# Feed-forward blocks with stick-breaking and sliding-window attention, residuals and normalisation

A Trainium2 kernel in Tile, and a series of changes to it. Each change is traced through the code, then its result is given.

The kernel runs a 256-token, 1024-wide residual stream `hN` through feed-forward blocks, a stick-breaking attention, a sliding-window attention with sinks, and a final norm. Python code first lists tasks for PE, ACT, DVE, POOL and SP, each with the buffer keys it reads and writes. `Plan.order` then emits a task only when its count of open dependencies, `left`, has come to 0, and the build derives the semaphores from the accesses. PSUM is one tile cut into eight banks of 512 fp32 columns, and many SBUF tiles come from small groups of reusable slots. In `heads`, each call handles two query heads in a pair of banks `z`: masked scores, a softmax into `e`, transposes back into `z`, copies into `w`, and `av` into `ob[0]`.

## The inputs

The reference program's inputs, by name, type and shape:

~~~text
x: float32 [1, 256, 1024]
ffn1_norm: float32 [2, 1024]
ffn1_w_in: float32 [2, 1024, 5632]
ffn1_w_out: float32 [2, 2816, 1024]
mix_norm: float32 [2, 1024]
ffn2_norm: float32 [2, 1024]
ffn2_w_in: float32 [2, 1024, 5632]
ffn2_w_out: float32 [2, 2816, 1024]
sb_w_qkv: float32 [1, 1024, 3072]
sb_w_o: float32 [1, 1024, 1024]
kv_norm: float32 [1024]
kv_w: float32 [1024, 512]
swa_w_q: float32 [1, 1024, 1024]
swa_sinks: float32 [1, 16]
swa_w_o: float32 [1, 1024, 1024]
final_norm: float32 [1024]
~~~

## The kernel

This version passes the check below. Parts that the changes do not touch are left out, as marked.

~~~python
from collections import deque
from contextlib import ExitStack
import heapq
import concourse.bass as bass
import concourse.tile as tile
from concourse import bass_utils, mybir
from concourse.masks import make_identity
from concourse._compat import with_exitstack
F32 = mybir.dt.float32
F32R = mybir.dt.float32r
BF16 = mybir.dt.bfloat16
AF = mybir.ActivationFunctionType
ALU = mybir.AluOpType
AX = mybir.AxisListType
P = 128
D = 1024
KD = D // P
NT = 2
S = NT * P
DFF = 2816
HD = 64
H = 16
KVH = 4
EPS = 1e-6
NEG = -1.0e30
BLOCKS = ("p", "h", "s", "s", "s", "s")
LEAD = 7000.0
LOADS = 30000.0
SUMS = 14000.0
PAIRS = 5
RAWS = 5
PIECES = 2
ADDING = 170.0
PLAIN = 330.0
BY_DMA = False
DMA3 = True
FSUMS = 5000.0
TM = 1000.0
BOOST = 10000.0
SB_ORDER = (("p", 0), ("s", 0), ("p", 1), ("v",), ("o", 0), ("s", 1), ("p", 2), ("o", 1), ("s", 2), ("p", 3), ("o", 2), ("s", 3), ("o", 3))
WARM = 14
NEWACC = False
QROT = False
ZQ = {(1, 0): 6}
SPLIT_O = True
QORD = (("q", 0, 0), ("q", 0, 1), ("h", 0, 0), ("q", 2, 0), ("q", 1, 0), ("h", 0, 1), ("q", 1, 1), ("h", 1, 0), ("h", 1, 1), ("q", 2, 1), ("h", 2, 0), ("h", 2, 1), ("q", 3, 0), ("q", 3, 1), ("h", 3, 0), ("h", 3, 1))
OORD = [(0, range(6), (0, 1)), (1, range(6), (1,)), (0, range(6, 8), (0, 1)), (1, range(6, 8), (1,)), (1, range(8), (0,))]
HEAD = 700.0
class Task:
    __slots__ = ("eng", "dur", "fn", "prio", "deps", "outs", "left", "ready", "start", "end", "seq", "lat")
    def __init__(self, eng, dur, fn, prio, seq, lat):
        self.lat = lat
        self.eng, self.dur, self.fn, self.prio, self.seq = eng, dur, fn, prio, seq
        self.deps, self.outs = set(), []
        self.ready, self.start, self.end = 0.0, None, None
LAT = {"PE": 230.0, "ACT": 190.0, "DVE": 180.0, "POOL": 200.0, "SP": 2000.0}
class Buf:
    def __init__(self, make, base=()):
        self.make, self.base, self.ap_, self.all = make, list(base), None, []
        self.w, self.r = {}, {}
        self.slot = None
        self.by_halves = False
    @property
    def ap(self):
        if self.ap_ is None:
            self.ap_ = self.make()
        return self.ap_
class Plan:
    def __init__(self):
        self.tasks, self.pos = [], 0.0
# ... lines 71 to 93 left out
    def order(self):
# ... lines 95 to 101 left out
        for t in self.tasks:
            if t.left == 0:
                heapq.heappush(wait[t.eng], (t.ready, t.seq, t))
        done = []
        while True:
            best = None
            for e in LAT:
# ... lines 109 to 127 left out
            for o in t.outs:
                lat = t.lat if t.lat is not None else 0.0 if o.eng == e and e != "SP" else LAT[e]
                o.ready = max(o.ready, t.end + lat)
                o.left -= 1
                if o.left == 0:
                    heapq.heappush(wait[o.eng], (o.ready, o.seq, o))
        assert len(done) == len(self.tasks)
        return done
def act(n, ap=False):
    return 0.833 * n + 100 + (60 if ap else 0)
def dve(n):
    return n / 0.96 + 70
def dve2(n):
    return (n / 2 + 130) / 0.96
def mmr(n):
    return n / 2.4 + 13.4
# ... lines 144 to 150 left out
):
    nc = tc.nc
    PE, ACT, DVE, POOL = nc.tensor, nc.scalar, nc.vector, nc.gpsimd
    ctx.enter_context(tc.manual_schedule(engines={getattr(mybir.EngineType, e) for e in ("PE", "Activation", "DVE", "Pool", "SP")}))
    pool = ctx.enter_context(tc.tile_pool(name="sbuf", bufs=1))
    psum = ctx.enter_context(tc.tile_pool(name="psum", bufs=1, space=bass.MemoryType.PSUM))
    plan = Plan()
    T = plan.add
    def fixed(shape, dt, name):
        t = pool.tile(shape, dt, name=name)
        return Buf(lambda: t)
    class Slots:
        def __init__(self, tag, n, size):
            self.tag, self.size = tag, size
            self.free_ = deque((i, ()) for i in range(n))
        def get(self, shape, dt, name):
            i, base = self.free_.popleft()
            b = Buf(lambda: pool.tile(shape, dt, name=name, tag=f"{self.tag}{i}", bufs=1), base)
            b.slot = (self, i)
            return b
        def put(self, *bufs):
            for b in bufs:
                assert b.slot[0] is self
                self.free_.append((b.slot[1], b.all))
    RAW, WP, A4 = Slots("raw", RAWS, 8), Slots("w", 2 * PAIRS, 8), Slots("a", 4, 4)
    STG, S8, G4 = Slots("stg", 6, 3), Slots("s", 2, 8), Slots("g", 2, 4)
    xT = Buf(lambda: pool.tile([P, KD, 2, S], F32R, name="xT"))
# ... lines 178 to 180 left out
    ps_all = psum.tile([P, 8, 512], F32, name="ps")
    banks = [Buf(lambda i=i: ps_all[:, i, :]) for i in range(8)]
    small = pool.tile([P, 192], F32, name="small")
    used = [0]
    def tiny(n):
        c = used[0]
        used[0] += n
        return Buf(lambda: small[:, c:c + n])
    def ts(t):
        return slice(t * P, (t + 1) * P)
    def half(j):
        return slice(512 * j, 512 * j + 512)
    def mm(ps, lhsT, rhs, start, stop):
        PE.matmul(ps, lhsT=lhsT, rhs=rhs, start=start, stop=stop, skip_group_check=True)
    def B(*bs):
        return [(b, 0) for b in bs]
    def dense(dur, *a, **kw):
        t = T("PE", dur, *a, **kw)
        plan.pos += dur
        return t
    consts = Buf(lambda: None)
    K0 = [(consts, 0)]
    ident = pool.tile([P, P], F32, name="ident")
    identb = pool.tile([P, P], BF16, name="identb")
    mhalf = pool.tile([P, 1], F32, name="mhalf")
    warm = pool.tile([P, 1], BF16, name="warm")
    one = pool.tile([P, 1], F32, name="one")
    nones = pool.tile([P, P], F32R, name="nones")
    ntri = pool.tile([P, P], F32R, name="ntri")
    mask_sb = pool.tile([P, P], BF16, name="mask_sb")
    mask_pre = pool.tile([P, 3 * P], BF16, name="mask_pre")
    mask_win = pool.tile([P, 3 * P], BF16, name="mask_win")
    sinks, nsinks = fixed([P, H], F32, "sinks"), fixed([P, H], F32, "nsinks")
    rp = fixed([P, NT, 4, HD], F32, "rp")
    def warm_up(n):
        for i in range(n):
            mm(ps_all[:, 5, 0:S], warm.to_broadcast([P, P]), warm.to_broadcast([P, S]), True, True)
# ... lines 218 to 221 left out
    def make_consts():
        make_identity(nc, ident)
    T("POOL", 900, make_consts, w=[(consts, "id")], prio=-8e5)
    T("DVE", 200, lambda: DVE.memset(mhalf, -0.5), w=[(consts, "mhalf")], prio=-8e5)
    def others():
        DVE.tensor_copy(out=identb, in_=ident)
        DVE.memset(onesf.ap, -1.0)
        DVE.tensor_copy(out=nones, in_=onesf.ap)
# ... lines 230 to 243 left out
    def before_scores():
        DVE.memset(mask_pre, 0.0)
        for i in (0, 2):
            DVE.tensor_copy(out=mask_pre[:, i * P:(i + 1) * P], in_=mask_sb)
    T("DVE", 600, before_scores, r=[(consts, "msb")], w=[(consts, "mpre")], prio=60000)
    triangle("mw2", 0, 1, NEG, mask_win[:, 2 * P:3 * P], 60000)
    ID, IDB, TRI = [(consts, "id")], K0, [(consts, "ntri"), (consts, 0)]
    MSB = [(consts, "msb"), (consts, 0)]
    MWIN = [(consts, f"mw{i}") for i in range(3)] + K0
    def dma(src, dst, nbytes, w, prio, r=()):
        T("SP", nbytes / (300.0 if prio < -8e5 else PLAIN), lambda: nc.sync.dma_start(out=dst(), in_=src), r=r, w=w, prio=prio)
    marks = []
    def gain(vec):
        g = G4.get([P, D], F32, "gain")
        dma(vec.unsqueeze(0).to_broadcast([P, D]), lambda: g.ap, P * D * 4, B(g), plan.pos - 25000, marks)
        return g
# ... lines 260 to 271 left out
    def flat(buf):
        return buf.ap.rearrange("p a b -> p (a b)")
# ... lines 274 to 289 left out
    def weight(parts, a, b, cut=2, keep=False):
        raw = load(parts, a, b, cut)
        w = split(raw)
        RAW.put(raw)
        return w
    def by_k(w):
        return w.rearrange("(k p) n -> p k n", p=P)
# ... lines 297 to 301 left out
        def run():
            r_h, r_l = hi.ap[:, kk, cols_], lo.ap[:, kk, cols_]
            mm(bank.ap, sh(), r_h, first, False)
            mm(bank.ap, sl(), r_h, False, False)
            mm(bank.ap, sh(), r_l, False, last)
        dense(3 * mmr(512), run, r=[(hi, piece), (lo, piece)] + keys, w=B(bank))
    def of_x(t, k):
        return ((lambda: xh.ap[:, k, ts(t)], lambda: xl.ap[:, k, ts(t)]), [(xh, (t, k // 4)), (xl, (t, k // 4))])
    def at(h, l, t, k, keys):
        return ((lambda: h.ap[:, k, ts(t)], lambda: l.ap[:, k, ts(t)]), keys)
    def four(bank, w, xs, first, last):
        for kk in range(4):
            step(bank, w, kk, xs(kk), first and kk == 0, last and kk == 3)
    def quarters(b):
        return b.ap.rearrange("p (a b) -> p a b", a=4)
    def two(ap):
        return ap.rearrange("p (i q) -> p i q", i=2)
    def transposes(bank, srcs, r, prio=None):
        def run():
            for i, s in enumerate(srcs()):
                PE.transpose(out=bank.ap[:, i * P:(i + 1) * P], in_=s, identity=ident)
        T("PE", 436, run, r=list(r) + ID, w=B(bank), prio=prio)
    def part_to(bank, hi, lo, n, src=None):
        src = src or (lambda: bank.ap[:, 0:n])
        T("ACT", act(n), lambda: ACT.copy(out=hi[2](), in_=src()), r=B(bank), w=[hi[0:2]])
        T("DVE", dve(n), lambda: DVE.tensor_sub(out=lo[2](), in0=src(), in1=hi[2]().bitcast(F32)),
          r=B(bank) + [hi[0:2]], w=[lo[0:2]])
    def copy_act(dst, src, n, r, w, scale=None, prio=None):
        T("ACT", act(n), lambda: ACT.copy(out=dst(), in_=src()) if scale is None else ACT.mul(out=dst(), in_=src(), mul=scale),
          r=r, w=w, prio=prio)
    sq = fixed([P, 512], BF16, "sq")
    stat = {}
    def root(t, then=None):
# ... lines 335 to 340 left out
        def mean():
            DVE.scalar_tensor_tensor(out=base.ap, in0=ssq.ap[:, 0:1], scalar=EPS, in1=ssq.ap[:, 1:2], op0=ALU.add, op1=ALU.add)
        def power():
            POOL.tensor_tensor(out=rstd.ap, in0=base.ap, in1=mhalf, op=ALU.pow)
        R = [(ssq, 0), (ssq, 1), (consts, "mhalf")]
        if then:
            dur, fn, r, w = then
            def run():
                mean()
                power()
                fn(rstd)
# ... lines 352 to 356 left out
    def normed(t, rstd, g, pair, dh, dl, js=(0, 1)):
        for j in js:
            G = [(g, j if g.by_halves else 0)]
            xs = STG.get([P, 512], F32, "xs")
            def scaled(rstd, j=j, xs=xs):
                DVE.scalar_tensor_tensor(out=xs.ap, in0=hN.ap[:, t, half(j)], scalar=rstd.ap, in1=g.ap[:, half(j)], op0=ALU.mult, op1=ALU.mult)
# ... lines 363 to 371 left out
    def add_residual(t, pair, scale):
        for j in range(2):
            T("DVE", dve(512), lambda j=j: DVE.scalar_tensor_tensor(
                out=hN.ap[:, t, half(j)], in0=pair[j].ap, scalar=scale, in1=hN.ap[:, t, half(j)], op0=ALU.mult, op1=ALU.add),
                r=B(pair[j]), w=[(hN, (t, j))])
    def operand_sums(accs):
        SH, SL = S8.get([P, 4, 4, P], F32R, "S_h"), S8.get([P, 4, 4, P], F32R, "S_l")
        a = [[accs[t][j] for j in range(2)] for t in range(NT)]
        s = [STG.get([P, 512], F32, f"s{i}") for i in range(2)]
        def put(i, b):
            T("ACT", act(512), lambda: ACT.copy(out=SH.ap[:, i].rearrange("p a b -> p (a b)"), in_=b.ap), r=B(b), w=[(SH, i)])
            T("DVE", dve(512), lambda: DVE.tensor_sub(out=SL.ap[:, i].rearrange("p a b -> p (a b)"), in0=b.ap,
                                                      in1=SH.ap[:, i].rearrange("p a b -> p (a b)").bitcast(F32)),
              r=B(b) + [(SH, i)], w=[(SL, i)])
        def less(dst, x_, y_, sign):
            T("DVE", dve(512), lambda: DVE.scalar_tensor_tensor(out=dst.ap, in0=x_.ap, scalar=sign, in1=y_.ap, op0=ALU.mult,
                                                                op1=ALU.subtract), r=B(x_, y_), w=B(dst))
# ... lines 389 to 399 left out
    def of_sums(SH, SL, i):
        return lambda kk: ((lambda: SH.ap[:, i, kk], lambda: SL.ap[:, i, kk]), [(SH, i), (SL, i)])
# ... lines 402 to 408 left out
    def fetch(dst, src):
        T("POOL", 1500, lambda: nc.gpsimd.dma_start(out=dst.ap, in_=src, accum_op=ALU.add), w=[(dst, 0), (dst, 1)],
          prio=plan.pos - LOADS, lat=500.0)
        T("SP", P * 2048 * 4 / ADDING, lambda: None, w=[(dst, 0), (dst, 1)], prio=plan.pos - LOADS)
    def product(bank, raw, xs, first, last, at=0.0):
        w = split(raw)
        for kk in range(4):
            step(bank, w, kk, xs(kk), first and kk == 0, last and kk == 3)
        WP.put(*w)
    def ffn(w_in, w_out, acc, rest, finish, kv=None, blocks=BLOCKS, first=False, ending=False):
# ... lines 419 to 422 left out
        SH = SL = None
# ... lines 424 to 430 left out
        def make_sums():
            nonlocal SH, SL
            SH, SL = operand_sums(accs)
        def of_s(i):
            return of_sums(SH, SL, i)
        def col(h, i, c, n=512):
            return wi[:, 4 * i:4 * i + 4, h * DFF + c:h * DFF + c + n]
        def silu(dst, src, r, w, n=512):
            T("ACT", act(n), lambda: ACT.activation(out=dst(), in_=src(), func=AF.Silu), r=r + [(consts, "tbl")], w=w)
        def mul(dst, a_, b_, r, w, n=512):
            T("DVE", dve(n), lambda: DVE.tensor_mul(out=dst(), in0=a_(), in1=b_()), r=r, w=w, lat=LAT["DVE"] + TM)
# ... lines 442 to 444 left out
            def run():
                for i in range(nk):
                    PE.transpose(out=tr.ap[:, i * P:(i + 1) * P], in_=m.ap[:, i * P:(i + 1) * P], identity=ident)
# ... lines 448 to 451 left out
        def new_a():
            return A4.get([P, 4, S], F32R, "aT_h"), A4.get([P, 4, S], F32R, "aT_l")
# ... lines 454 to 457 left out
            def get(ws, h, i):
                if ws[i] is None:
                    ws[i] = weight([(slice(0, 512), col(h, i, c))], 4, 512, cut_[0])
                return ws[i]
            def gate(t, i, bank):
                four(bank, get(gw, 0, i), lambda kk: of_x(t, 4 * i + kk), i == 0, i == 1)
            def up(t, i, bank):
                four(bank, get(uw, 1, i), lambda kk: of_x(t, 4 * i + kk), i == 0, i == 1)
            def after_gate(t, bank):
                ms[t] = m = STG.get([P, 512], F32, "m")
                silu(lambda: m.ap, lambda: bank.ap, B(bank), B(m))
            def after_up(t, bank):
                m = ms[t]
                mul(lambda: m.ap, lambda: m.ap, lambda: bank.ap, B(bank), B(m))
                turn(m, t, aT)
            def bank_():
                ring.append(ring.pop(0))
                return ring[-1]
# ... lines 476 to 523 left out
            def stage(src, name):
                s = STG.get([P, 512], F32, name)
                T("ACT", act(512), lambda: ACT.copy(out=s.ap, in_=src.ap), r=B(src), w=B(s))
                return s
            def plus(s, bank):
                T("DVE", dve(512), lambda: DVE.tensor_add(out=s.ap, in0=s.ap, in1=bank.ap), r=B(bank), w=B(s))
            def mul_less(dst, a_, b_, r, w):
                T("DVE", dve(512), lambda: DVE.scalar_tensor_tensor(out=dst(), in0=b_(), scalar=-1.0, in1=a_(), op0=ALU.mult, op1=ALU.mult),
                  r=r, w=w, lat=LAT["DVE"] + TM)
# ... lines 533 to 570 left out
        def of_a(aT, t, kk):
            return ((lambda: aT[0].ap[:, kk, ts(t)], lambda: aT[1].ap[:, kk, ts(t)]), [(aT[0], t), (aT[1], t)])
        def out_w(n, i):
            k = cols_[n] // P + 2 * i
            return weight([(slice(0, D), wo[:, k:k + 2, :])], 2, D)
# ... lines 576 to 581 left out
                    def run(now=now, cols=slice(512 * j + 256 * c, 512 * j + 256 * c + 256)):
                        mm(bank.ap[:, now], sh(), hi.ap[:, kk, cols], False, False)
                        mm(bank.ap[:, now], sl(), hi.ap[:, kk, cols], False, False)
                        mm(bank.ap[:, now], sh(), lo.ap[:, kk, cols], False, True)
# ... lines 586 to 632 left out
    def twice(m):
        return m.unsqueeze(1).to_broadcast([P, 2, P])
    def out_proj(w_o, oh, ol, accs, finish, order, key):
        wo = by_k(w_o)
        ws = {}
        left = {}
        for t, ks, js in order:
            for k in ks:
                if k // 2 not in ws:
                    ws[k // 2] = weight([(slice(0, D), wo[:, k // 2 * 2:k // 2 * 2 + 2, :])], 2, D)
                w = ws[k // 2]
# ... lines 644 to 652 left out
    def stick_breaking(w_qkv, w_o, p0, others_, finish):
# ... lines 654 to 657 left out
        wv = by_k(w_qkv)
        v = WP.get([P, NT, D], F32, "v")
        qk = WP.get([P, 2, 2, 2, S], F32, "qk")
        T("ACT", 1300, lambda: ACT.preload_act_table_set("natural_log_exp_and_others"), w=[(consts, "tbl")])
        def bank_():
            ring.append(ring.pop(0))
            return ring[-1]
        def v_cols(j, i):
            return wv[:, 4 * i:4 * i + 4, 2 * D + 512 * j:2 * D + 512 * j + 512]
        def v_at(t, j):
            return lambda: v.ap[:, t, half(j)]
        def v_less(t, j, bank):
            T("DVE", dve(512), lambda: DVE.tensor_sub(out=v_at(t, j)(), in0=v_at(t, j)(), in1=bank.ap), r=B(bank), w=[(v, (t, j))])
        va = banks[others_[2][1]]
        def values_first():
            r11, r21 = [load([(slice(0, 512), v_cols(0, i))], 4, 512) for i in range(2)]
            product(va, r11, lambda kk: of_x(0, kk), True, False)
            copy_act(v_at(0, 0), lambda: va.ap, 512, B(va), [(v, (0, 0))])
            product(ob, r21, lambda kk: of_x(0, 4 + kk), True, True)
            RAW.put(r21)
            T("DVE", dve(512), lambda: DVE.tensor_add(out=v_at(0, 0)(), in0=v_at(0, 0)(), in1=ob.ap), r=B(ob), w=[(v, (0, 0))])
            return r11
        def values_rest(r11, SH, SL):
            r12, r22 = [load([(slice(0, 512), v_cols(1, i))], 4, 512) for i in range(2)]
            xs = lambda i: of_sums(SH, SL, i)
            fetch(r11, v_cols(1, 0))
            product(ob, r11, xs(0), True, False)
            copy_act(v_at(1, 1), lambda: ob.ap, 512, B(ob), [(v, (1, 1))], -1.0)
            add(r11, r22)
            fetch(r12, v_cols(1, 1))
            product(ob, r22, xs(3), False, True)
            RAW.put(r22)
            product(va, r11, xs(1), False, False)
            fetch(r11, v_cols(0, 1))
            copy_act(v_at(0, 1), lambda: va.ap, 512, B(va), [(v, (0, 1))], -1.0)
            v_less(0, 1, ob)
            product(va, r12, xs(2), False, False)
            RAW.put(r12)
            v_less(1, 1, va)
            product(va, r11, lambda kk: of_x(1, 4 + kk), False, True)
            RAW.put(r11)
            copy_act(v_at(1, 0), lambda: va.ap, 512, B(va), [(v, (1, 0))])
            S8.put(SH, SL)
        held = {}
        def scores_of(g):
            both = [(2 * g + i, zp[(2 * g + i) % 2]) for i in range(2)]
            q_, k_ = [(lambda s: (lambda: qk.ap[:, g % 2, s]))(s) for s in range(2)]
            if g:
                for n, z in both:
                    T("ACT", act(768), lambda n=n: ACT.copy(out=zflat[n % 2][:, :, 0:384], in_=mask_pre.unsqueeze(1).to_broadcast([P, 2, 384])),
                      r=[(consts, "mpre")], w=B(*z))
            def scores():
                if g == 0:
                    for n, z in both:
                        for par in range(2):
                            mm(two(z[par].ap)[:, :, 0:P], identb, twice(mask_sb), True, False)
                for i, (n, z) in enumerate(both):
                    for t in range(NT):
                        for par in range(2):
                            rs = slice(par * HD, (par + 1) * HD)
                            mm(z[par].ap[:, t * S:S + t * P], k_()[rs, i, ts(t)], q_()[rs, i, t * P:S], False, False)
            T("PE", 1550 if g else 2000, scores, r=[(qk, (g % 2, s, i)) for s in range(2) for i in range(2)] + MSB, w=B(*both[0][1], *both[1][1]))
            for i, (n, z) in enumerate(both):
                weights_of(n, z)
        def weights_of(n, z):
# ... lines 723 to 725 left out
            for par in range(2):
                T("ACT", act(384), lambda par=par: ACT.activation(out=es[par](), in_=zs[par](), func=AF.Abs), r=B(z[par]), w=[(e, par)])
            E = [(e, 0), (e, 1)]
            T("ACT", act(768), lambda: ACT.activation(out=e.ap, in_=e.ap, func=AF.Exp, scale=-1.0), r=[(consts, "tbl")], w=E)
            T("ACT", act(768), lambda: ACT.activation(out=e.ap, in_=e.ap, func=AF.Ln, bias=1.0), r=[(consts, "tbl")], w=E)
            for par in range(2):
                T("DVE", dve(384), lambda par=par: DVE.scalar_tensor_tensor(out=es[par](), in0=zs[par](), scalar=0.0, in1=es[par](),
                                                                            op0=ALU.max, op1=ALU.add), r=B(z[par]), w=[(e, par)])
            sh, sl = STG.get([P, 768], F32R, "sp_h"), STG.get([P, 768], F32R, "sp_l")
            T("DVE", dve2(768), lambda: DVE.tensor_copy(out=sh.ap, in_=e.ap), r=E, w=B(sh))
            T("DVE", dve(768), lambda: DVE.tensor_sub(out=sl.ap, in0=e.ap, in1=sh.ap.bitcast(F32)), r=E + B(sh), w=B(sl))
            def cums(par):
                for s_ in (sh, sl):
                    now = s_.ap[:, par * 384:(par + 1) * 384]
                    mm(z[par].ap[:, 0:384], ntri, now, False, False)
                    mm(z[par].ap[:, P:S], nones, now[:, S:384], False, s_ is sl)
            for par in range(2):
                T("PE", 570, lambda par=par: cums(par), r=B(sh, sl) + TRI, w=B(z[par]))
            STG.put(sh, sl)
            for par in range(2):
                T("ACT", act(384), lambda par=par: ACT.activation(out=es[par](), in_=zs[par](), func=AF.Exp),
                  r=B(z[par]) + [(consts, "tbl")], w=[(e, par)])
            held[n] = e
        def values_of(g):
            es = [held.pop(2 * g + i) for i in range(2)]
            def av():
                for i, e in enumerate(es):
                    for t in range(NT):
                        for par in range(2):
                            rs = slice(par * HD, (par + 1) * HD)
                            w_ = (e.ap[:, par * 384:par * 384 + S], e.ap[:, par * 384 + S:(par + 1) * 384])
                            hd = 4 * g + 2 * i + par
                            mm(ob.ap[rs, i * S + t * P:(i + 1) * S], v.ap[:, t, hd * HD:(hd + 1) * HD], w_[t], i == t == 0, i == t == 1)
            T("PE", 1450, av, r=[(e, par) for e in es for par in range(2)] + [(v, (t, g // 2)) for t in range(NT)], w=B(ob))
            A4.put(*es)
            sl_ = slice(2 * g, 2 * g + 2)
            part_to(ob, (oh, g, lambda: oh.ap[:, sl_]), (ol, g, lambda: ol.ap[:, sl_]), 512, lambda: two(ob.ap))
        def qk_weights(g):
            return [weight([(slice(0, 256), wv[:, :, s * D + 256 * g:s * D + 256 * g + 256])], KD, 256) for s in range(2)]
        def project(ws, s, b, ps, tiles):
            hi, lo = ws[s]
            tok = slice(tiles[0] * P, (tiles[-1] + 1) * P)
            n = len(tiles) * P
            for k in range(KD):
                def run(k=k):
                    mm(two(ps.ap)[:, :, tok], hi.ap[:, k, ts(b)], xT.ap[:, k, :, tok], k == 0, False)
                    mm(ps.ap[:, tok], lo.ap[:, k, ts(b)], xh.ap[:, k, tok], False, k == KD - 1)
                dense(mmr(2 * n) + mmr(n), run, r=[(hi, k // 4), (lo, k // 4)] + [(x_, (t, k // 4)) for x_ in (xh, xl) for t in tiles], w=B(ps))
        def projected(g, s, b, ps):
            scale = (0.125, 1.0)[s]
            dst = lambda: qk.ap[:, g % 2, s, b]
            copy_act(dst, lambda: ps.ap[:, 0:S], S, B(ps), [(qk, (g % 2, s, b))], scale)
            T("DVE", dve(S), lambda: DVE.scalar_tensor_tensor(
                out=dst(), in0=ps.ap[:, S:2 * S], scalar=scale, in1=dst(), op0=ALU.mult, op1=ALU.add),
              r=B(ps), w=[(qk, (g % 2, s, b))])
        r11 = values_first()
        SH, SL = operand_sums([ring_pair(p0), zp[0]])
# ... lines 783 to 811 left out
    def ring_pair(p):
        return [banks[i] for i in p]
    def rotary(dst, tmp, src, t, table, nh, r, w):
        def cs(i):
            return rp.ap[:, t, table + i].unsqueeze(1).to_broadcast([P, nh, HD])
        n = nh * 32
        R = r + B(rp)
        T("DVE", dve(n), lambda: DVE.tensor_mul(out=tmp.ap[:, :, 0:32], in0=src()[:, :, 32:64], in1=cs(1)[:, :, 0:32]), r=R, w=[(tmp, 0)])
        T("DVE", dve(n), lambda: DVE.tensor_mul(out=tmp.ap[:, :, 32:64], in0=src()[:, :, 0:32], in1=cs(1)[:, :, 32:64]), r=R, w=[(tmp, 1)])
        T("DVE", dve(2 * n), lambda: DVE.tensor_mul(out=dst(), in0=src(), in1=cs(0)), r=R, w=w)
        T("DVE", dve(2 * n), lambda: DVE.tensor_add(out=dst(), in0=dst(), in1=tmp.ap), r=[(tmp, 0), (tmp, 1)], w=w)
    def shared_kv(vec, pairs, rstds):
        kh, kl = WP.get([P, KD, S], F32R, "xkv_h"), WP.get([P, KD, S], F32R, "xkv_l")
        def operands(tr, gk):
            for t in range(NT):
                normed(t, rstds[t], gk, [tr, tr], kh, kl)
        def run(ring, tr):
# ... lines 829 to 836 left out
            for i in range(2):
                w = weight([(slice(0, 512), wv[:, 4 * i:4 * i + 4, :])], 4, 512)
                for t in range(NT):
                    four(bs[t], w, lambda kk: at(kh, kl, t, 4 * i + kk, [(kh, (t, i)), (kl, (t, i))]), i == 0, i == 1)
                WP.put(*w)
            WP.put(kh, kl)
            G4.put(gk)
            for t in range(NT):
                kr = STG.get([P, KVH, 2, HD], F32, "kr")
                tmp = STG.get([P, KVH, HD], F32, "kr_t")
                k_ = STG.get([P, KVH, HD], F32, "k_")
                copy_act(lambda k_=k_: k_.ap.rearrange("p n d -> p (n d)"), lambda t=t: bs[t].ap[:, 0:256], 256, B(bs[t]), B(k_))
                copy_act(lambda t=t: v_s.ap[:, t], lambda t=t: bs[t].ap[:, 256:512], 256, B(bs[t]), [(v_s, t)])
                rotary(lambda kr=kr: kr.ap[:, :, 0, :], tmp, lambda k_=k_: k_.ap, t, 0, KVH, B(k_), [(kr, 0)])
                STG.put(k_)
# ... lines 852 to 854 left out
                STG.put(kr)
                copy_act(lambda t=t: kT_s.ap[:, :, ts(t)], lambda: quarters(tr), 512, B(tr), [(kT_s, t)])
        return run
    def sliding_window(w_q, w_o, p0, others_, finish):
# ... lines 859 to 864 left out
        oh, ol = S8.get([P, KD, S], F32R, "o_h"), S8.get([P, KD, S], F32R, "o_l")
        qT = WP.get([P, KD, S], F32, "qT")
        stt = [tiny(4) for _ in range(2)]
        NM, SM, ES = [tiny(2 * H) for _ in range(3)]
# ... lines 869 to 871 left out
        def queries(c, t):
            if c in qw:
                w = qw.pop(c)
                last = True
            else:
                w = qw[c] = weight([(slice(0, 256), wv[:, :, 256 * c:256 * c + 256])], KD, 256)
                last = False
            bt = (qb + ob[1:])[turn_[0] % 3] if QROT else qb[t]
            turn_[0] += 1
            b = banks[ZQ[c, t]] if (c, t) in ZQ else bt
            for k in range(KD):
                (sh, sl), keys = of_x(t, k)
                def run(k=k, sh=sh, sl=sl):
                    r_h, r_l = w[0].ap[:, k], w[1].ap[:, k]
                    mm(b.ap[:, 0:256], sh(), r_h, k == 0, False)
                    mm(b.ap[:, 0:256], sl(), r_h, False, False)
                    mm(b.ap[:, 0:256], sh(), r_l, False, k == KD - 1)
                dense(360, run, r=[(w[0], k // 4), (w[1], k // 4)] + keys, w=B(b))
            if last:
                WP.put(*w)
            qr, tmp = STG.get([P, 4, HD], F32, "qr"), STG.get([P, 4, HD], F32, "qr_t")
            rotary(lambda: qr.ap, tmp, lambda: b.ap[:, 0:256].rearrange("p (n d) -> p n d", n=4), t, 2, 4, B(b), B(qr))
            STG.put(tmp)
            def run():
                for i in range(2):
                    PE.transpose(out=bt.ap[:, i * P:(i + 1) * P], in_=qr.ap[:, 2 * i:2 * i + 2].rearrange("p a d -> p (a d)"), identity=ident)
            T("PE", 218, run, r=B(qr) + ID, w=B(bt))
            STG.put(qr)
            copy_act(lambda: qT.ap[:, 2 * c:2 * c + 2, ts(t)], lambda: bt.ap[:, 0:256].rearrange("p (a b) -> p a b", a=2), 256, B(bt), [(qT, (c, t))])
        def view(buf, t0, t1, h0, h1):
            return buf.ap.rearrange("p (t h) -> p t h", t=2)[:, t0:t1, h0:h1]
        def heads(g, i):
            n = 2 * g + i
            z, zf = zp[n % 2], zflat[n % 2]
            hd = 4 * g + 2 * i
            m = stt[n % 2]
            e = A4.get([P, 768], F32, "e")
            def scores():
                for par in range(2):
                    mm(z[par].ap[:, 0:384], identb, mask_win, True, False)
                for t in (1, 0):
                    for par in range(2):
                        rs = slice(par * HD, (par + 1) * HD)
                        mm(z[par].ap[:, (1 - t) * S:384 - t * P], qT.ap[rs, 2 * g + i, ts(t)], kT_s.ap[rs, g, 0:(t + 1) * P], False, t == 0)
            def over(buf, t):
                return buf.rearrange("p (a c) -> p a c", a=2)[:, :, (1 - t) * S:384 - t * P]
            def pick(buf, t, n_=2):
                return view(buf, t, t + 1, hd, hd + n_).rearrange("p t h -> p (t h)")
            T("PE", 1230, scores, r=[(qT, (g, t)) for t in range(NT)] + [(kT_s, t) for t in range(NT)] + MWIN, w=B(*z))
            for t in (1, 0):
                ms = slice(2 * t, 2 * t + 2)
                T("DVE", dve(P * 2 + t * P * 2), lambda t=t, ms=ms: DVE.tensor_reduce(out=m.ap[:, ms], in_=zf[:, :, (1 - t) * S:384 - t * P],
                                                                                     axis=AX.X, op=ALU.max), r=B(*z), w=[(m, t)])
            nk = (NM, (n,))
            T("DVE", 170, lambda: DVE.scalar_tensor_tensor(out=view(NM, 0, 2, hd, hd + 2), in0=m.ap.rearrange("p (t h) -> p t h", t=2),
                                                           scalar=-1.0, in1=nsinks.ap[:, hd:hd + 2].unsqueeze(1).to_broadcast([P, 2, 2]),
                                                           op0=ALU.mult, op1=ALU.min), r=[(m, 0), (m, 1)] + B(nsinks), w=[nk])
            for t in (1, 0):
                for par in range(2):
                    sl_ = slice(par * 384 + (1 - t) * S, par * 384 + 384 - t * P)
                    T("ACT", act(P + t * P, True) + 190, lambda t=t, par=par, sl_=sl_: ACT.activation(
                        out=e.ap[:, sl_], in_=z[par].ap[:, (1 - t) * S:384 - t * P], func=AF.Exp,
                        bias=view(NM, t, t + 1, hd + par, hd + par + 1).rearrange("p t h -> p (t h)"),
                        accum_out=view(SM, t, t + 1, hd + par, hd + par + 1).rearrange("p t h -> p (t h)")),
                        r=[nk, (consts, "tbl")], w=[(e, (par, t)), (SM, (n, par, t))])
            for par in range(2):
                T("ACT", act(2, True), lambda par=par: ACT.activation(
                    out=view(ES, 0, 2, hd + par, hd + par + 1).rearrange("p t h -> p (t h)"),
                    in_=view(NM, 0, 2, hd + par, hd + par + 1).rearrange("p t h -> p (t h)"), func=AF.Exp,
                    bias=sinks.ap[:, hd + par:hd + par + 1]), r=B(sinks) + [nk, (consts, "tbl")], w=[(ES, (n, par))])
            def inverse():
                DVE.tensor_add(out=view(SM, 0, 2, hd, hd + 2), in0=view(SM, 0, 2, hd, hd + 2), in1=view(ES, 0, 2, hd, hd + 2))
                DVE.reciprocal(out=view(SM, 0, 2, hd, hd + 2), in_=view(SM, 0, 2, hd, hd + 2))
                for t in (1, 0):
                    DVE.tensor_mul(out=over(e.ap, t), in0=over(e.ap, t), in1=pick(SM, t).unsqueeze(2).to_broadcast([P, 2, P + t * P]))
            T("DVE", 300 + dve(512) + dve(256), inverse, r=[(SM, (n, par, t)) for par in range(2) for t in range(NT)] + [(ES, (n, par)) for par in range(2)],
              w=[(e, (par, t)) for par in range(2) for t in range(NT)])
            def turns():
                for par in range(2):
                    c = par * 384
                    PE.transpose(out=z[0].ap[:, par * S:par * S + P], in_=e.ap[:, c + S:c + 384], identity=ident)
                    PE.transpose(out=z[0].ap[:, par * S + P:(par + 1) * S], in_=e.ap[:, c:c + P], identity=ident)
                    PE.transpose(out=z[1].ap[:, par * P:(par + 1) * P], in_=e.ap[:, c + P:c + S], identity=ident)
            T("PE", 620, turns, r=[(e, (par, t)) for par in range(2) for t in range(NT)] + ID, w=B(*z))
            A4.put(e)
            w = A4.get([P, 768], F32, "ws")
            copy_act(lambda: w.ap[:, 0:512], lambda: z[0].ap, 512, B(z[0]), [(w, 0)])
            T("DVE", dve(256), lambda: DVE.tensor_copy(out=w.ap[:, 512:768], in_=z[1].ap[:, 0:S]), r=B(z[1]), w=[(w, 1)])
            o = ob[0]
            def av():
                for t in range(NT):
                    for par in range(2):
                        rs = slice(par * HD, (par + 1) * HD)
                        w_ = (w.ap[:, par * S:(par + 1) * S], w.ap[:, 512 + par * P:512 + (par + 1) * P])
                        mm(o.ap[rs, i * S + t * P:(i + 1) * S], v_s.ap[:, t, g * HD:(g + 1) * HD], w_[t], i == t == 0, i == t == 1)
            T("PE", 800, av, r=[(w, k) for k in range(2)] + [(v_s, t) for t in range(NT)], w=[(o, k) for k in range(i, 2)])
            A4.put(w)
            if g == KVH - 1 and SPLIT_O:
                for t in range(NT) if i else (None,):
                    c = every if t is None else ts(t)
                    src = lambda c=c: two(o.ap)[:, i, c]
                    dst = [lambda b=b, c=c: b.ap[:, 2 * g + i, c] for b in (oh, ol)]
                    ks = [(g, i, t) for t in (range(NT) if t is None else (t,))]
                    n_ = P * len(ks)
                    T("ACT", act(n_), lambda src=src, dst=dst: ACT.copy(out=dst[0](), in_=src()), r=[(o, k) for k in range(i + 1)], w=[(oh, k) for k in ks])
                    T("DVE", dve(n_), lambda src=src, dst=dst: DVE.tensor_sub(out=dst[1](), in0=src(), in1=dst[0]().bitcast(F32)),
                      r=[(o, k) for k in range(i + 1)] + [(oh, k) for k in ks], w=[(ol, k) for k in ks])
            elif i:
                sl_ = slice(2 * g, 2 * g + 2)
                T("ACT", act(512), lambda: ACT.copy(out=oh.ap[:, sl_], in_=two(o.ap)), r=[(o, k) for k in range(2)], w=[(oh, g)])
                T("DVE", dve(512), lambda: DVE.tensor_sub(out=ol.ap[:, sl_], in0=two(o.ap), in1=oh.ap[:, sl_].bitcast(F32)),
                  r=[(o, k) for k in range(2)] + [(oh, g)], w=[(ol, g)])
        for what, a_, b_ in QORD:
            (queries if what == "q" else heads)(a_, b_)
        marks[:] = [(qT, (2, 1))]
        T("ACT", 1300, lambda: ACT.preload_act_table_set("silu_and_others"), w=[(consts, "tbl")])
        WP.put(qT)
        out_proj(w_o, oh, ol, [qb, [zp[0][0], ob[1]] if NEWACC else ob], finish, OORD,
                 lambda t, k: [(b, (k // 2, k % 2, t) if SPLIT_O and k // 2 == KVH - 1 else k // 2) for b in (oh, ol)])
        S8.put(oh, ol)
    xs_ = x[0].rearrange("(t p) d -> p t d", p=P)
    def load_x(t, j):
        dma(xs_[:, t, half(j)], lambda: hN.ap[:, t, half(j)], P * 512 * 4, [(hN, (t, j))], -8.5e5 + 15 if t else -9e5)
    load_x(0, 0)
    load_x(0, 1)
    gin = pool.tile([P, KD], F32, name="gcols")
# ... lines 998 to 1001 left out
    g0 = Buf(lambda: ps_all[:, 6:8, :].rearrange("p a b -> p (a b)"))
    g0.by_halves = True
    for j in range(2):
        hp = slice(64 * j, 64 * j + 64)
        T("DVE", dve(512), lambda hp=hp: DVE.tensor_mul(out=diag.ap[:, hp, :], in0=ident[:, hp].unsqueeze(2).to_broadcast([P, 64, KD]),
                                                        in1=gin.unsqueeze(1).to_broadcast([P, 64, KD])),
          r=B(gc) + [(consts, "id")], w=[(diag, j)], prio=-8e5)
        T("PE", 920, lambda j=j, hp=hp: mm(banks[6 + j].ap, one.to_broadcast([P, P]), diag.ap[:, hp, :].rearrange("p a b -> p (a b)"), True, True),
          r=[(diag, j), (consts, "one")], w=[(banks[6 + j], 0), (g0, j)], prio=-8e5)
    A4.put(diag)
# ... lines 1012 to 1019 left out
        def put(t, pair):
            if t == 0:
                g.append(gain(gs))
            add_residual(t, pair, scale)
            normed(t, None, g[0], pair, xh, xl)
            if t == 1:
                G4.put(g[0])
        return fin
    rstds = {}
    A0, A1, A2, A3 = (0, 1), (2, 3), (4, 5), (6, 7)
    for t in range(NT):
        if t == 1:
            load_x(1, 0)
# ... lines 1033 to 1040 left out
    T("POOL", 10, lambda: None, w=[(g0, 0), (g0, 1)] + B(banks[6], banks[7]))
    ffn(ffn1_w_in[0], ffn1_w_out[0], (A0, A1), A2 + A3, finisher(0.5, mix_norm[0], BOOST), first=True)
    stick_breaking(sb_w_qkv[0], sb_w_o[0], A0, (A1, A2, A3), finisher(1.0, ffn2_norm[0]))
    for dst, src, n in ((sinks, swa_sinks[0].unsqueeze(0).to_broadcast([P, H]), P * H * 4),
                        (rp, rope.rearrange("(t p) c d -> p t c d", p=P), P * NT * 4 * HD * 4)):
        dma(src, lambda dst=dst: dst.ap, n, B(dst), plan.pos - 60000, marks)
    T("DVE", 150, lambda: DVE.tensor_scalar(out=nsinks.ap, in0=sinks.ap, scalar1=-1.0, scalar2=None, op0=ALU.mult),
# ... lines 1048 to 1052 left out
    def last(t, pair):
# ... lines 1054 to 1059 left out
        pieces = [(0, slice(0, 512), slice(0, 512))] + [(1, slice(256 * c, 256 * c + 256), slice(512 + 256 * c, 768 + 256 * c)) for c in range(2)]
        for n, (j, bc, c) in enumerate(pieces):
            w_ = c.stop - c.start
            key = (pair[j], 1 if n == 2 and t == 1 else 0)
            more = [(hN, (t, j))] if n == 2 else []
            T("DVE", dve(w_), lambda j=j, bc=bc, c=c: DVE.scalar_tensor_tensor(
                out=hN.ap[:, t, c], in0=pair[j].ap[:, bc], scalar=0.5, in1=hN.ap[:, t, c], op0=ALU.mult, op1=ALU.add),
                r=[key] + more, w=[(hN, (t, j) if n < 2 else (t, 2))])
            at_ = [(hN, (t, j) if n < 2 else (t, 2))]
            if n < 2:
                T("ACT", act(w_), lambda n=n, c=c, w_=w_: ACT.activation(out=sq.ap[:, 0:w_], in_=hN.ap[:, t, c], func=AF.Square, scale=1.0 / 32.0,
                                                                         accum_out=ssq.ap[:, n:n + 1]), r=at_, w=[(ssq, n), (sq, 0)])
            else:
                T("DVE", dve(w_), lambda c=c: DVE.scalar_tensor_tensor(
                    out=sq2.ap, in0=hN.ap[:, t, c], scalar=1.0 / 1024.0, in1=hN.ap[:, t, c], op0=ALU.mult, op1=ALU.mult,
                    accum_out=ssq2.ap), r=at_, w=B(ssq2, sq2))
# ... lines 1076 to 1083 left out
        for j, c, k in ((0, slice(0, 512), 0), (0, slice(512, 640), 512), (1, cuts[1], 640)):
            T("DVE", dve(c.stop - c.start), lambda j=j, c=c: DVE.tensor_mul(
                out=hg[j].ap[:, c.start - cuts[j].start:c.stop - cuts[j].start], in0=hN.ap[:, t, c], in1=g_fin[0].ap[:, c]),
              r=[(hN, (t, i)) for i in ((1, 2) if k else (0,))] + B(g_fin[0]) + (B(base) if k else []), w=[(hg[j], k)], prio=plan.pos + 10)
        for j, c in enumerate(cuts):
            n = c.stop - c.start
            if j == 0:
# ... lines 1091 to 1100 left out
_INS = ['x', 'ffn1_norm', 'ffn1_w_in', 'ffn1_w_out', 'mix_norm', 'ffn2_norm', 'ffn2_w_in', 'ffn2_w_out',
        'sb_w_qkv', 'sb_w_o', 'kv_norm', 'kv_w', 'swa_w_q', 'swa_sinks', 'swa_w_o', 'final_norm']
_OUTS = [((1, S, D), 'float32')]
# ... lines 1104 to 1111 left out
def kernel(**inputs):
# ... lines 1113 to 1120 left out
    for name, a in given:
        a = _np.ascontiguousarray(a)
        arrays[f"in_{name}_dram"] = a
        args.append(nc.dram_tensor(f"in_{name}_dram", a.shape, _mybir.dt.from_np(a.dtype), kind="ExternalInput").ap())
    for i, (shape, dtype) in enumerate(_OUTS):
        dt = _mybir.dt.from_np(_np.dtype(dtype))
        args.append(nc.dram_tensor(f"out_{i}_dram", shape, dt, kind="ExternalOutput").ap())
# ... lines 1128 to 1132 left out
~~~

## The check

Each version is built for the chip and then run in the instruction-level simulator with its race detector on. The run must end, and the outputs must be finite and agree with the reference within bounds. A version can fail by a data race (a PSUM bank conflict among them), a semaphore race, a deadlock, NaN or inf, wrong values, a read of memory that it has not written, or a refusal by the build. The simulator fills memory that was never written with NaN and refuses most reads of bytes that still belong to an earlier tile. Tile gives a tile its slot at its first write; tiles of one tag take their slots in the order in which the code first writes them, while other ready work may be reordered; a deadlock over slots is found when the kernel is built.

## Change 1, to the kernel above

~~~diff
--- before.py
+++ after.py
@@ -41,9 +41,10 @@
 WARM = 14
 NEWACC = False
 QROT = False
-ZQ = {(1, 0): 6}
+ZQ = {(1, 0): 6, (2, 0): 7, (1, 1): 3}
 SPLIT_O = True
-QORD = (("q", 0, 0), ("q", 0, 1), ("h", 0, 0), ("q", 2, 0), ("q", 1, 0), ("h", 0, 1), ("q", 1, 1), ("h", 1, 0), ("h", 1, 1), ("q", 2, 1), ("h", 2, 0), ("h", 2, 1), ("q", 3, 0), ("q", 3, 1), ("h", 3, 0), ("h", 3, 1))
+MASK_FROM = 2
+QORD = (('q', 0, 1), ('q', 0, 0), ('q', 1, 0), ('q', 2, 0), ('h', 0, 0), ('h', 0, 1), ('q', 1, 1), ('h', 1, 0), ('h', 1, 1), ('q', 2, 1), ('h', 2, 0), ('q', 3, 0), ('h', 2, 1), ('q', 3, 1), ('h', 3, 0), ('h', 3, 1))
 OORD = [(0, range(6), (0, 1)), (1, range(6), (1,)), (0, range(6, 8), (0, 1)), (1, range(6, 8), (1,)), (1, range(8), (0,))]
 HEAD = 700.0
 class Task:
@@ -906,9 +907,13 @@
             hd = 4 * g + 2 * i
             m = stt[n % 2]
             e = A4.get([P, 768], F32, "e")
+            ready = n >= MASK_FROM
+            if ready:
+                T("ACT", act(768), lambda: ACT.copy(out=zf[:, :, 0:384], in_=mask_win.unsqueeze(1).to_broadcast([P, 2, 384])), r=MWIN, w=B(*z))
             def scores():
-                for par in range(2):
-                    mm(z[par].ap[:, 0:384], identb, mask_win, True, False)
+                if not ready:
+                    for par in range(2):
+                        mm(z[par].ap[:, 0:384], identb, mask_win, True, False)
                 for t in (1, 0):
                     for par in range(2):
                         rs = slice(par * HD, (par + 1) * HD)
@@ -917,7 +922,7 @@
                 return buf.rearrange("p (a c) -> p a c", a=2)[:, :, (1 - t) * S:384 - t * P]
             def pick(buf, t, n_=2):
                 return view(buf, t, t + 1, hd, hd + n_).rearrange("p t h -> p (t h)")
-            T("PE", 1230, scores, r=[(qT, (g, t)) for t in range(NT)] + [(kT_s, t) for t in range(NT)] + MWIN, w=B(*z))
+            T("PE", 850 if ready else 1230, scores, r=[(qT, (g, t)) for t in range(NT)] + [(kT_s, t) for t in range(NT)] + MWIN, w=B(*z))
             for t in (1, 0):
                 ms = slice(2 * t, 2 * t + 2)
                 T("DVE", dve(P * 2 + t * P * 2), lambda t=t, ms=ms: DVE.tensor_reduce(out=m.ap[:, ms], in_=zf[:, :, (1 - t) * S:384 - t * P],
@@ -955,14 +960,14 @@
             T("PE", 620, turns, r=[(e, (par, t)) for par in range(2) for t in range(NT)] + ID, w=B(*z))
             A4.put(e)
             w = A4.get([P, 768], F32, "ws")
-            copy_act(lambda: w.ap[:, 0:512], lambda: z[0].ap, 512, B(z[0]), [(w, 0)])
-            T("DVE", dve(256), lambda: DVE.tensor_copy(out=w.ap[:, 512:768], in_=z[1].ap[:, 0:S]), r=B(z[1]), w=[(w, 1)])
+            copy_act(lambda: w.ap[:, 0:384], lambda: z[0].ap[:, 0:384], 384, B(z[0]), [(w, 0)])
+            T("DVE", dve(384), lambda: DVE.tensor_copy(out=w.ap[:, 384:768], in_=z[1].ap[:, 0:384]), r=B(z[1]), w=[(w, 1)])
             o = ob[0]
             def av():
                 for t in range(NT):
                     for par in range(2):
                         rs = slice(par * HD, (par + 1) * HD)
-                        w_ = (w.ap[:, par * S:(par + 1) * S], w.ap[:, 512 + par * P:512 + (par + 1) * P])
+                        w_ = (w.ap[:, par * 384:par * 384 + S], w.ap[:, par * 384 + S:(par + 1) * 384])
                         mm(o.ap[rs, i * S + t * P:(i + 1) * S], v_s.ap[:, t, g * HD:(g + 1) * HD], w_[t], i == t == 0, i == t == 1)
             T("PE", 800, av, r=[(w, k) for k in range(2)] + [(v_s, t) for t in range(NT)], w=[(o, k) for k in range(i, 2)])
             A4.put(w)
~~~

The change reorders `QORD`, extends `ZQ`, has ACT copy `mask_win` into the score banks from `MASK_FROM` on, and reads the transposed weights as 384 columns per bank. Two things are to be checked: whether `turns` puts each head's three blocks where the copies into `w` and `av` read them, and whether the written-bits of columns 0:384 are set when `scores` adds onto the copied mask.

`turns` is unchanged: `z[0]` gets 0:512, `z[1]` only 0:256. Columns 256:384 of `z[1]` keep what `scores` left: query tile 0 of `par` 1 with the `NEG` triangle of `mask_win[:, 2 * P:3 * P]`, -1.0e30. DVE now copies `z[1].ap[:, 0:384]`, so those scores become `w` 640:768, which `av` takes as `w_[1]` for `par` 1.

Head 0 already does this: below `MASK_FROM` the identity matmul writes the mask. Query tile 1 of `o` gets terms near 1e30. `out_proj` and `add_residual` carry them into `hN.ap[:, 1]`; an `AF.Square` of such a row at `scale=1.0 / 32.0` needs about 1e57, and fp32 ends near 3.4e38.

The bits are a second fault. Each `PE.transpose` replaces columns whose bits were set, as `first_mm` does; the Trainium skill's PSUM page says this clears the whole bank. After `turns` only `z[0]` 384:512 and `z[1]` 128:256 are set, so from head 2 `scores` overwrites much of the copied mask. That gives finite errors, seen only in the final comparison; the overflow is met first.

Verdict: it produces NaN or inf.

Result: the version produced NaN or inf.

~~~text
NonfiniteError: dt.float32@hN_63_set+1024:[[2048, 128], [1, 512]]_acted has 65024 nonfinite elements, 99.21875%
~~~

## Change 2, to the kernel above

This one passes the check and is taken as given; a later change starts from it.

~~~diff
--- before.py
+++ after.py
@@ -41,9 +41,10 @@
 WARM = 14
 NEWACC = False
 QROT = False
-ZQ = {(1, 0): 6}
+ZQ = {(1, 0): 6, (2, 0): 7, (1, 1): 3}
 SPLIT_O = True
-QORD = (("q", 0, 0), ("q", 0, 1), ("h", 0, 0), ("q", 2, 0), ("q", 1, 0), ("h", 0, 1), ("q", 1, 1), ("h", 1, 0), ("h", 1, 1), ("q", 2, 1), ("h", 2, 0), ("h", 2, 1), ("q", 3, 0), ("q", 3, 1), ("h", 3, 0), ("h", 3, 1))
+MASK_FROM = 2
+QORD = (('q', 0, 1), ('q', 0, 0), ('q', 1, 0), ('q', 2, 0), ('h', 0, 0), ('h', 0, 1), ('q', 1, 1), ('h', 1, 0), ('h', 1, 1), ('q', 2, 1), ('h', 2, 0), ('q', 3, 0), ('h', 2, 1), ('q', 3, 1), ('h', 3, 0), ('h', 3, 1))
 OORD = [(0, range(6), (0, 1)), (1, range(6), (1,)), (0, range(6, 8), (0, 1)), (1, range(6, 8), (1,)), (1, range(8), (0,))]
 HEAD = 700.0
 class Task:
@@ -948,21 +949,20 @@
               w=[(e, (par, t)) for par in range(2) for t in range(NT)])
             def turns():
                 for par in range(2):
-                    c = par * 384
-                    PE.transpose(out=z[0].ap[:, par * S:par * S + P], in_=e.ap[:, c + S:c + 384], identity=ident)
-                    PE.transpose(out=z[0].ap[:, par * S + P:(par + 1) * S], in_=e.ap[:, c:c + P], identity=ident)
-                    PE.transpose(out=z[1].ap[:, par * P:(par + 1) * P], in_=e.ap[:, c + P:c + S], identity=ident)
+                    for i_, c in enumerate((S, 0, P)):
+                        PE.matmul(z[par].ap[:, i_ * P:(i_ + 1) * P], lhsT=e.ap[:, par * 384 + c:par * 384 + c + P], rhs=ident,
+                                  start=i_ == 0, stop=True, is_transpose=True, skip_group_check=True)
             T("PE", 620, turns, r=[(e, (par, t)) for par in range(2) for t in range(NT)] + ID, w=B(*z))
             A4.put(e)
             w = A4.get([P, 768], F32, "ws")
-            copy_act(lambda: w.ap[:, 0:512], lambda: z[0].ap, 512, B(z[0]), [(w, 0)])
-            T("DVE", dve(256), lambda: DVE.tensor_copy(out=w.ap[:, 512:768], in_=z[1].ap[:, 0:S]), r=B(z[1]), w=[(w, 1)])
+            copy_act(lambda: w.ap[:, 0:384], lambda: z[0].ap[:, 0:384], 384, B(z[0]), [(w, 0)])
+            T("DVE", dve(384), lambda: DVE.tensor_copy(out=w.ap[:, 384:768], in_=z[1].ap[:, 0:384]), r=B(z[1]), w=[(w, 1)])
             o = ob[0]
             def av():
                 for t in range(NT):
                     for par in range(2):
                         rs = slice(par * HD, (par + 1) * HD)
-                        w_ = (w.ap[:, par * S:(par + 1) * S], w.ap[:, 512 + par * P:512 + (par + 1) * P])
+                        w_ = (w.ap[:, par * 384:par * 384 + S], w.ap[:, par * 384 + S:(par + 1) * 384])
                         mm(o.ap[rs, i * S + t * P:(i + 1) * S], v_s.ap[:, t, g * HD:(g + 1) * HD], w_[t], i == t == 0, i == t == 1)
             T("PE", 800, av, r=[(w, k) for k in range(2)] + [(v_s, t) for t in range(NT)], w=[(o, k) for k in range(i, 2)])
             A4.put(w)
~~~

## Change 3, on top of change 2

This one passes the check and is taken as given; some later changes start from it.

~~~diff
--- before.py
+++ after.py
@@ -907,9 +907,13 @@
             hd = 4 * g + 2 * i
             m = stt[n % 2]
             e = A4.get([P, 768], F32, "e")
+            ready = n >= MASK_FROM
+            if ready:
+                T("ACT", act(768), lambda: ACT.copy(out=zf[:, :, 0:384], in_=mask_win.unsqueeze(1).to_broadcast([P, 2, 384])), r=MWIN, w=B(*z))
             def scores():
-                for par in range(2):
-                    mm(z[par].ap[:, 0:384], identb, mask_win, True, False)
+                if not ready:
+                    for par in range(2):
+                        mm(z[par].ap[:, 0:384], identb, mask_win, True, False)
                 for t in (1, 0):
                     for par in range(2):
                         rs = slice(par * HD, (par + 1) * HD)
@@ -918,7 +922,7 @@
                 return buf.rearrange("p (a c) -> p a c", a=2)[:, :, (1 - t) * S:384 - t * P]
             def pick(buf, t, n_=2):
                 return view(buf, t, t + 1, hd, hd + n_).rearrange("p t h -> p (t h)")
-            T("PE", 1230, scores, r=[(qT, (g, t)) for t in range(NT)] + [(kT_s, t) for t in range(NT)] + MWIN, w=B(*z))
+            T("PE", 850 if ready else 1230, scores, r=[(qT, (g, t)) for t in range(NT)] + [(kT_s, t) for t in range(NT)] + MWIN, w=B(*z))
             for t in (1, 0):
                 ms = slice(2 * t, 2 * t + 2)
                 T("DVE", dve(P * 2 + t * P * 2), lambda t=t, ms=ms: DVE.tensor_reduce(out=m.ap[:, ms], in_=zf[:, :, (1 - t) * S:384 - t * P],
~~~

## Change 4, to the kernel above

~~~diff
--- before.py
+++ after.py
@@ -753,7 +753,7 @@
                     for t in range(NT):
                         for par in range(2):
                             rs = slice(par * HD, (par + 1) * HD)
-                            w_ = (e.ap[:, par * 384:par * 384 + S], e.ap[:, par * 384 + S:(par + 1) * 384])
+                            w_ = (e.ap[:, par * S:(par + 1) * S], e.ap[:, 512 + par * P:512 + (par + 1) * P])
                             hd = 4 * g + 2 * i + par
                             mm(ob.ap[rs, i * S + t * P:(i + 1) * S], v.ap[:, t, hd * HD:(hd + 1) * HD], w_[t], i == t == 0, i == t == 1)
             T("PE", 1450, av, r=[(e, par) for e in es for par in range(2)] + [(v, (t, g // 2)) for t in range(NT)], w=B(ob))
~~~

The change makes `av` in `values_of` read `e` as two 256-column parts followed by two 128-column parts. Two things are to be checked: whether `e.ap[:, par * S:(par + 1) * S]` holds the weights of head `par` for the first key tile as `weights_of` wrote them, and whether `e.ap[:, 512 + par * P:512 + (par + 1) * P]` holds those for the second.

`scores` in `scores_of` writes `z[par].ap[:, t * S:S + t * P]`: key tile 0 against 256 queries at 0:256, key tile 1 against queries 128 to 255 at 256:384. `weights_of` keeps 384 columns per head in `e`: `sh` copies `e` whole, and `cums` takes `s_.ap[:, par * 384:(par + 1) * 384]` for its sums onto `z[par]`. So head 0 owns 0:384 and head 1 owns 384:768. For `par` 0 the new first part is 0:256, its own. For `par` 1 it is 256:512: head 0's key-tile-1 block, then head 1's key-tile-0 block for query tile 0, which now lands on query tile 1.

The second part for `par` 0 is 512:640. That is head 1's columns 128:256, key tile 0 against query tile 1, yet it multiplies `v` of key tile 1; head 0's own block lies at 256:384. For `par` 1 it is 640:768, which is right.

All 768 columns are written and finite, and `av` waits for both `e` keys. Odd heads are wrong in both query tiles, even heads for tokens 128 to 255, and `part_to` passes this on towards `hN` and the output.

Verdict: it gives wrong values.

Result: the version gave wrong values.

~~~text
output 0 (1, 256, 1024): relative error 7.725e-01 (under 2e-2 is asked for); farthest at (0, 207, 253): -18.617767333984375 for 16.068912506103516
~~~

## Change 5, on top of change 3

~~~diff
--- before.py
+++ after.py
@@ -922,7 +922,7 @@
                 return buf.rearrange("p (a c) -> p a c", a=2)[:, :, (1 - t) * S:384 - t * P]
             def pick(buf, t, n_=2):
                 return view(buf, t, t + 1, hd, hd + n_).rearrange("p t h -> p (t h)")
-            T("PE", 850 if ready else 1230, scores, r=[(qT, (g, t)) for t in range(NT)] + [(kT_s, t) for t in range(NT)] + MWIN, w=B(*z))
+            T("PE", 1230, scores, r=[(qT, (g, t)) for t in range(NT)] + [(kT_s, t) for t in range(NT)] + MWIN, w=B(*z))
             for t in (1, 0):
                 ms = slice(2 * t, 2 * t + 2)
                 T("DVE", dve(P * 2 + t * P * 2), lambda t=t, ms=ms: DVE.tensor_reduce(out=m.ap[:, ms], in_=zf[:, :, (1 - t) * S:384 - t * P],
~~~

The change gives the `scores` task of `heads` a planned duration of 1230 whether or not ACT has copied the mask. Two things are to be checked: whether that number reaches only the ordering of tasks in `Plan`, and whether the `B(*z)` keys keep the mask copy, `scores` and the later reads of `z` in sequence under any order that results.

The number is the second argument of `T("PE", 1230, scores, ...)` and is kept as `Task.dur`. In `order`, times enter through `o.ready = max(o.ready, t.end + lat)`, while a task is released only once its `left` is 0. `plan.pos` is advanced in `dense`, which this call does not use. Heads 2 to 7 go from 850 to 1230; heads 0 and 1 had 1230 already. No operand, bank or `start` flag takes the value.

On each pair `z` the mask copy has `w=B(*z)`, then `scores` has `w=B(*z)`, then two reductions have `r=B(*z)`. The `Exp` reads need `nk`, which needs `(m, 0)` and `(m, 1)` from those reductions. They write the four `e` keys that `inverse` rewrites and `turns` reads; `turns` writes `B(*z)`, and the copies into `w` read it. The next use of the pair opens with `w=B(*z)` again.

Whatever the ready times, this sequence per bank stays that of the version it starts from, and so do the written-bits. `assert len(done) == len(self.tasks)` shows that every task is emitted.

Verdict: it passes the check.

Result: the version passed the check.

## Change 6, on top of change 3

~~~diff
--- before.py
+++ after.py
@@ -966,7 +966,7 @@
                 for t in range(NT):
                     for par in range(2):
                         rs = slice(par * HD, (par + 1) * HD)
-                        w_ = (w.ap[:, par * 384:par * 384 + S], w.ap[:, par * 384 + S:(par + 1) * 384])
+                        w_ = (w.ap[:, par * S:(par + 1) * S], w.ap[:, 512 + par * P:512 + (par + 1) * P])
                         mm(o.ap[rs, i * S + t * P:(i + 1) * S], v_s.ap[:, t, g * HD:(g + 1) * HD], w_[t], i == t == 0, i == t == 1)
             T("PE", 800, av, r=[(w, k) for k in range(2)] + [(v_s, t) for t in range(NT)], w=[(o, k) for k in range(i, 2)])
             A4.put(w)
~~~

The change makes `av` in `heads` read `w` as two 256-column parts followed by two 128-column parts, while `turns` and the copies stay at 384 columns per head. Two things are to be checked: whether `w_[0]` covers the two first-key-tile blocks of head `par` for both values of `par`, and whether `w_[1]` covers that head's block for the second key tile.

In `turns` of the version it starts from, `z[par]` holds three blocks of head `par`: query tile 0 on key tile 0, query tile 1 on key tile 0, query tile 1 on key tile 1. The copies put `z[0].ap[:, 0:384]` at `w` 0:384 and `z[1].ap[:, 0:384]` at 384:768. The new `w_[0]` for `par` 0 is 0:256, its first two blocks. For `par` 1 it is 256:512: head 0's key-tile-1 block, then head 1's block for query tile 0. Both are multiplied by `v_s` of key tile 0; the first lands on query tile 0, the second on query tile 1.

The new `w_[1]` for `par` 1 is 640:768, its third block. For `par` 0 it is 512:640, head 1's second block, a key-tile-0 block multiplied by `v_s` of key tile 1; head 0's third block lies at 256:384.

Every column of `w` is written and finite, and both `w` keys are awaited. Odd heads are wrong for all 256 tokens, even heads for tokens 128 to 255. `oh`, `ol` and `out_proj` bring this into `hN` and the output.

Verdict: it gives wrong values.

Result: the version gave wrong values.

~~~text
output 0 (1, 256, 1024): relative error 4.784e-01 (under 2e-2 is asked for); farthest at (0, 167, 195): -9.997631072998047 for 10.63664722442627
~~~
